# A change to a kernel

A Trainium2 kernel in raw Bass. Each change is traced through the code before it is run; then its result is given, and at the end why.

## The inputs

From the reference program:

~~~python
D_MODEL = 1024
BATCH = 1
SEQ = 256
DEPTH = 2
HEAD_DIM = 64
EPS = 1e-6
SWA_Q_HEADS = 8
SWA_KV_HEADS = 2
SWA_GROUP = SWA_Q_HEADS // SWA_KV_HEADS
WINDOW = 128
BLOCK = 128
SWA_WIDTH = SWA_Q_HEADS * HEAD_DIM
KV_WIDTH = SWA_KV_HEADS * HEAD_DIM
SSM_WIDTH = D_MODEL // 2
SSM_GROUP_CH = 16
SSM_GROUPS = SSM_WIDTH // SSM_GROUP_CH
SSM_STATE = 64
DT_MIN = 0.001
DT_MAX = 0.1
EVEN_IN = SWA_WIDTH + 2 * KV_WIDTH + SSM_WIDTH
EVEN_MIX = SWA_WIDTH + SSM_WIDTH
SB_HEADS = D_MODEL // HEAD_DIM
SB_WIDTH = SB_HEADS * HEAD_DIM
SB_BLOCK = 128
D_FF = -(-8 * D_MODEL // (3 * 256)) * 256
N_EVEN = (DEPTH + 1) // 2
N_ODD = DEPTH // 2
DEPTH_2 = 1
M_HEADS = 4
M_HEAD_DIM = 128
M_WIDTH = M_HEADS * M_HEAD_DIM
CONV_W = 4
CHUNK = 128
A_HEADS = 8
A_HEAD_DIM = 64
A_WIDTH = A_HEADS * A_HEAD_DIM
DIL_PATTERNS = ((128, 1), (512, 4), (2048, 16))
N_BUCKETS = 32
MAX_DISTANCE = 2048
MIX_WIDTH = M_WIDTH + A_WIDTH
IN_COLS = 3 * M_WIDTH + 2 * M_HEADS + 3 * A_WIDTH
PEER_HEADS = 8
def setup_inputs(seed=0):
    out = dict(first_inputs(seed))
    for name, value in second_inputs(seed + 1).items():
        if name != "x":
            out[name + "_2"] = value
    return out
def setup_inputs(seed=0):
    import zlib
    import numpy as np
    out = dict(_drawn_inputs(seed))
    spreads = {}
    factors = {'even_norm': 7.186,
     'q_norm': 8.0,
     'k_norm': 8.0,
     'sinks': 4.777,
     'ssm_a_re': 8.0,
     'ssm_b_re': 3.072,
     'ssm_b_im': 3.118,
     'ssm_c_re': 3.052,
     'ssm_c_im': 3.043,
     'ssm_b_glu': 8.0,
     'odd_norm': 4.078,
     'norm1_g_2': 4.67,
     'conv_b_2': 6.433,
     'ig_b_2': 200.0,
     'mh_norm_g_2': 8.0,
     'skip_m_2': 8.0,
     'qn_g_2': 8.0,
     'kn_g_2': 8.0,
     'norm2_g_2': 8.0,
     'w_query_2': 5.814,
     'sub_keys1_2': 5.986,
     'sub_keys2_2': 5.9,
     'expert_u_2': 6.449,
     'expert_v_2': 5.792}
    for name, (base, spread) in spreads.items():
        noise = np.random.default_rng([zlib.crc32(name.encode()), seed]).standard_normal(out[name].shape)
        drawn = base * np.exp(spread * noise) if base else spread * noise
        out[name] = __import__('jax').numpy.asarray(drawn.astype(out[name].dtype))
    for name, factor in factors.items():
        out[name] = (out[name] * factor).astype(out[name].dtype)
    return out
~~~

## The kernel

This version passes the check below. Parts that the changes do not touch are left out, as marked.

~~~python
from contextlib import ExitStack
import numpy as np
import concourse.bass as bass
from concourse import mybir
P = 128
D = 1024
T = 256
NT = T // P
KC = D // P
RING = 3
UNROLL = 2 * RING
FC = 2816 // P
HD = 64
SG = 16
LC = 4
NB = T // LC
NH = 8
MH = 4
PH = 8
# ... lines 20 to 22 left out
HALF = NE1 // 2
OWN_LOWS = HALF + 2
SHARED_LOWS = (33, 57)
# ... lines 26 to 60 left out
def strip_names():
# ... lines 62 to 81 left out
    names += [("peer", "q", j) for j in range(2 * PH)]
# ... lines 83 to 87 left out
CONST = {}
PARAM = {}
# ... lines 90 to 106 left out
def build(nc, A, out):
    with ExitStack() as ctx:
# ... lines 109 to 137 left out
        ps = ctx.enter_context(nc.psum_tensor("ps", [P, 8, 512], F32))
        def k(name, a=0, b=None):
            lo, hi = CONST[name]
            return const[:, lo + a:(hi if b is None else lo + b)]
        def prm(name, a=0, b=None):
            lo, hi = PARAM[name]
            return param[:, lo + a:(hi if b is None else lo + b)]
# ... lines 145 to 251 left out
        r_sc = L(2 * PH, NT, P)
        r_v = L(NT, 2 * PH, TOPK)
        r_i = L(NT, 2 * PH, TOPK)
        r_if = L(NT, 2 * PH, TOPK)
        r_c = L(2, 256)
        r_vc = L(NT, PH, TOPK)
        r_ic = L(NT, PH, TOPK)
        r_hl = L(2, NT * PH * TOPK)
        r_hlf = L(2, NT * PH * TOPK)
        r_e = L(3, NT * PH * TOPK)
        r_sum = L(1, NT * PH)
# ... lines 263 to 268 left out
        strip_done = sem("strip_done")
# ... lines 270 to 301 left out
        hT_low = sem("hT_low")
# ... lines 303 to 307 left out
        evac = sem("evac")
# ... lines 309 to 346 left out
        w_masked = sem("w_masked")
# ... lines 348 to 370 left out
        hm_used = sem("hm_used")
        ym_ready = sem("ym_ready")
        key_done = sem("key_done")
        key_out = sem("key_out")
        route_dve = sem("route_dve")
        route_act = sem("route_act")
        route_ready = sem("route_ready")
        eT_done = sem("eT_done")
        gelu_done = sem("gelu_done")
        up_half = sem("up_half")
        up_sum = sem("up_sum")
        first_ready = sem("first_ready")
        onehot_ready = sem("onehot_ready")
        spread = sem("spread")
        gate_free = sem("gate_free")
        act_chain = sem("act_chain")
        dve_chain = sem("dve_chain")
        pool_chain = sem("pool_chain")
        out_done = sem("out_done")
        block = ctx.enter_context(nc.Block())
        class Chain:
            def __init__(self, eng, s):
                self.eng, self.s, self.n = eng, s, 0
            def add(self, ins):
                self.n += 1
                ins.then_inc(self.s, 1)
            def wait(self):
                self.eng.wait_ge(self.s, self.n)
            def link(self, ins):
                self.add(ins)
                self.wait()
        def norm_at(i, c):
            bank = NORM_BANKS[i][c // 2]
            return ps[:, bank, (c % 2) * T:(c % 2 + 1) * T]
        def in_bank(n):
            return (6, 7, 0, 1, 2, 3)[n]
        def up_bank(e):
            return (4, 5, 2)[e % 3] if e < HALF else 5 - e % 2
        def by_head(bank, a):
            return ps[:, bank, a * P:(a + 1) * P].rearrange("p (g x) -> p g x", g=4)[:, :, 0:4].rearrange(
                "p g (h r) -> p h g r", h=2)
        def odd_bank(j, n):
            return (5, 7)[n] if j < 2 else 4 + n
        def z_bank(h):
            return h % 4 if h < 14 else 4 + h % 2
        def half_tiles(eng, first, step, left_out=0):
            with eng.Fori(0, HALF // UNROLL) as i:
                for u in range(UNROLL):
                    step(first + u, i)
            for e in range(HALF // UNROLL * UNROLL, HALF - left_out):
                step(first + e, None)
        def small_load(eng, name, dst, src):
            eng.dma_start(dst, src).then_inc(small_in[SMALL.index(name)], 16)
        def small_wait(eng, name):
            eng.wait_ge(small_in[SMALL.index(name)], 16 * SMALL_N[name])
        @block.sync
        def _(sp):
            tokens = A["x"].rearrange("b (a p) d -> p (b a) d", p=P)
            for a in range(NT):
                small_load(sp, "x%d" % a, x_s[:, a, :], tokens[:, a, :])
            for n in range(RING):
                sp.dma_start(ring[:, n, :], A["strips"][n]).then_inc(strip_landed[n], 16)
            small_load(sp, "ssm", e_BC.rearrange("p a b c d -> p (a b c d)"), A["ssm_bc"])
            small_load(sp, "ssm", e_B.rearrange("p a b c -> p (a b c)"), A["ssm_b"])
            small_load(sp, "const", const[:, N_FIRST:], A["const"][:, N_FIRST:])
            rounds = NS // RING
            with sp.Fori(1, rounds) as i:
                for j in range(RING):
                    sp.wait_ge(low_ready, RING * i + (j + 1 - RING))
                    sp.dma_start(ring[:, j, :], A["strips"][RING * i + j]).then_inc(strip_landed[j], 16)
            for n in range(rounds * RING, NS):
                sp.wait_ge(low_ready, n + 1 - RING)
                sp.dma_start(ring[:, n % RING, :], A["strips"][n]).then_inc(strip_landed[n % RING], 16)
            result = out.rearrange("b (a p) d -> p (b a) d", p=P)
            for a in range(NT):
                for b in range(2):
# ... lines 447 to 451 left out
        def _(pe):
# ... lines 453 to 530 left out
            nproj = [0]
            def proj_bank():
                m = nproj[0]
                nproj[0] += 1
                if m >= 2:
                    pe.wait_ge(evac, m - 1)
                return 4 + m % 2
            def proj_fm(name, fresh=None, x=hT):
                w = split(AT[name])
                strip_fm(ps[:, proj_bank(), 0:T], w, fresh, x)
# ... lines 541 to 580 left out
                            cols, tok = slice(c * T, (c + 1) * T), slice(a * P, (a + 1) * P)
                            o = ps[:, b, a * T:(a + 1) * T]
                            pe.matmul(o, hT_hi[:, 4 * half + c, tok], w[0][:, cols],
                                      start=half == 0 and a == 0 and c == 0, stop=False, skip_group_check=True)
                            pe.matmul(o, hT_lo[:, 4 * half + c, tok], w[0][:, cols], start=False, stop=False,
                                      skip_group_check=True)
                    low_halves(w)
                    for a in range(NT):
                        for c in range(4):
                            cols, tok = slice(c * T, (c + 1) * T), slice(a * P, (a + 1) * P)
                            mm = pe.matmul(ps[:, b, a * T:(a + 1) * T], hT_hi[:, 4 * half + c, tok], w[1][:, cols],
                                           start=False, stop=half == 1 and c == 3, skip_group_check=True)
                    mm.then_inc(strip_done, 1)
            def turn_x(i, a, b):
                pe.wait_ge(x_ready, 4 * (i - 1) + 2 * a + b + 1)
                for c in range(4 * b, 4 * b + 4):
                    mm = pe.transpose(norm_at(i, c)[:, a * P:(a + 1) * P], x_s[:, a, c * P:(c + 1) * P], ident)
                    if a == NT - 1:
                        mm.then_inc(turned, 1)
            def widen_scale(i):
                pe.wait_ge(diag_ready, NT * (i + 1))
                for a in range(NT):
                    mm = pe.matmul(ps[:, SCALE_BANK[i], a * P:(a + 1) * P], ones, scale_diag[:, a, :], start=True, stop=True)
                mm.then_inc(scale_wide, 1)
            def norm(i):
                if i in SCALED_OUT:
                    for b in range(2):
                        turn_x(i, NT - 1, b)
                    return
                for a in range(NT):
                    if i == 0:
                        small_wait(pe, "x%d" % a)
                    pe.wait_ge(diag_ready, NT * i + a + 1)
                    for c in range(KC):
                        mm = pe.matmul(norm_at(i, c)[:, a * P:(a + 1) * P], x_s[:, a, c * P:(c + 1) * P],
# ... lines 616 to 627 stand in the diff
                    low_halves(w)
                    for a in range(NT):
                        for b in range(2):
                            mm = times(a, b, hi, 1)
                    mm.then_inc(strip_done, 1)
                    return
                for b in range(2):
                    times(0, b, hi, 0)
                    times(0, b, lo, 0)
                low_halves(w)
                for b in range(2):
                    times(0, b, hi, 1, True).then_inc(part_done, 1)
                times(1, 0, hi, 0)
                times(1, 0, lo, 0)
                times(1, 0, hi, 1, True).then_inc(part_done, 1)
                if turn in SCALED_OUT:
                    turn_x(turn, 0, 0)
                times(1, 1, hi, 0)
                times(1, 1, lo, 0)
                times(1, 1, hi, 1, True).then_inc(strip_done, 1)
                if turn in SCALED_OUT:
                    turn_x(turn, 0, 1)
            def out_rows(i, name, ns, order=range(KC), slots=range(KC)):
                for n in ns:
# ... lines 652 to 658 stand in the diff
                        mm = pe.matmul(ps[:, bank, 16 * a:16 * a + 16], sq[:, c, a * P:(a + 1) * P],
                                       k("head_sel", 16 * c, 16 * c + 16), start=(c == 0), stop=(c == chunks - 1))
                mm.then_inc(sq_summed, 1)
            def head_rows(sq, bank):
                for c in range(8):
                    g = c % 4
                    mm = pe.matmul(ps[32 * g:32 * g + 32, bank, 0:T], k("pair_sel", 32 * (c // 4), 32 * (c // 4) + 32),
                                   sq[:, c, :], start=(c < 4), stop=(c >= 4), skip_group_check=True)
                mm.then_inc(sq_summed, 1)
            def heads_turned(sums, bank):
                for a in range(NT):
                    mm = pe.transpose(ps[:, bank, a * P:(a + 1) * P], sums[:, a * P:(a + 1) * P], ident)
                mm.then_inc(sq_turned, 1)
            def key_spread(head, first, chunks, bank):
                for c in range(chunks):
                    for a in range(NT):
                        for g in range(2):
                            at = first + 2 * c + g
                            wide = head[:, a, at:at + 1].broadcast_to([P, HD])
                            cols = (c % 2) * T + a * P
                            mm = pe.matmul(ps[g * HD:(g + 1) * HD, bank + c // 2, cols:cols + P], wide, ident,
                                           start=True, stop=True)
                mm.then_inc(rt_wide, 1)
            def attention(t, qk, heads, ns=range(NH)):
                pe.wait_ge(rt_used, t + 1)
                for n in ns:
                    jq, half, jk, vc = heads[n]
                    if n >= 4:
                        pe.wait_ge(score_out, NH * t + n - 3)
                    lo, hi = HD * half, HD * half + HD
                    pe.matmul(ps[:, n % 4, 0:P], qk[lo:hi, jq, 0:P], qk[lo:hi, jk, 0:P],
                              start=True, stop=True)
                    pe.matmul(ps[:, n % 4, P:3 * P], qk[lo:hi, jq, P:T], qk[lo:hi, jk, :],
                              start=True, stop=True).then_inc(score_done, 1)
            def even():
# ... lines 694 to 702 left out
                def block_in(js):
                    pe.wait_ge(in_ready, 2 * (LC - 1))
                    pe.wait_ge(evac, nproj[0])
                    for j in js:
                        for part in range(2):
                            for t in range(LC):
                                for q in range(4):
                                    lo, at = 32 * q, (2 * j + part) * NB
                                    m = (e_E[lo:lo + 32, part, LC - 2 - t, j, :] if t < LC - 1
                                         else e_B[lo:lo + 32, part, j, :])
                                    mm = pe.matmul(ps[:, 4 + q, at:at + NB], m, e_u[lo:lo + 32, j, t, :],
# ... lines 714 to 716 left out
                def values_turned():
                    pe.wait_ge(evac, nproj[0])
# ... lines 719 to 745 left out
                def y_state(j):
                    pe.wait_ge(back, j + 1)
                    for t in range(LC):
                        last = t == LC - 1
                        terms = ((0, 0, 0), (0, 1, 1), (1, 0, 1), (1, 1, 0)) if j < 2 else ((0, 0, 0), (1, 0, 1))
                        for n, (part, turn, of) in enumerate(terms):
                            for q in range(4):
                                m = e_F[:, part, 4 * j + q, 0 if last else t + 1, :]
                                y, h = y_at(j, t)[32 * q:32 * q + 32], e_turn[:, j % 2, turn, of, q * NB:(q + 1) * NB]
                                mm = pe.matmul(y if last else y[:, 1:NB], m, h if last else h[:, 0:NB - 1],
                                               start=last and n == 0, stop=(n == len(terms) - 1),
# ... lines 757 to 792 left out
                for j in range(1, 4):
                    proj_fm(("even", "q", j))
                proj_fm(("even", "u", 0))
                small_wait(pe, "const")
                small_wait(pe, "ssm")
                pe.wait_ge(evac, 5)
                head_sums(e_sq, 5, 1)
                proj_fm(("even", "u", 1))
                pe.wait_ge(rt_ready, 1)
                in_matrices()
                proj_fm(("even", "u", 2))
# ... lines 804 to 806 left out
                proj_fm(("even", "u", 3))
# ... lines 808 to 814 left out
                nproj[0] += 1
# ... lines 816 to 831 left out
            def mlp(n, name):
# ... lines 833 to 836 left out
                def down(strip, c, i=None):
                    w = split(strip, i)
                    pe.wait_ge(ff_ready, FC * n + c + 1 if i is None else 2 * i + (FC * n + c + 1))
                    first, last = i is None and c == 0, i is None and c == FC - 1
                    rows(w, a_hi[:, c % 2, :], a_lo[:, c % 2, :], first, last, 2 * n + 2 if last else None)
# ... lines 842 to 850 left out
                last = base + 2 + 3 * (FC - 2)
                gate_up(last, 4 + (FC - 1) % 2)
                down(last + 2, FC - 2)
                down(last + 3, FC - 1)
            def odd():
                def query_key(j, n, fresh=None):
                    strip_fm(ps[:, odd_bank(j, n), 0:T], split(AT[("odd", "qk"[n], j)]), fresh)
                    nproj[0] += 1
                def z(j):
                    pe.wait_ge(evac, nproj[0])
                    if j >= 2:
                        pe.wait_ge(w_masked, j - 1)
                    for h in (2 * j, 2 * j + 1):
                        lo = HD * (h % 2)
                        b = z_bank(h)
                        pe.matmul(ps[:, b, 0:T], o_kT[lo:lo + HD, j, 0:P], o_qT[lo:lo + HD, j, :],
                                  start=True, stop=True, skip_group_check=True)
                        mm = pe.matmul(ps[:, b, T:3 * P], o_kT[lo:lo + HD, j, P:T],
                                       o_qT[lo:lo + HD, j, P:T], start=False, stop=True,
                                       skip_group_check=True)
                    mm.then_inc(z_done, 1)
                def cum(j):
                    if j == 0:
                        pe.wait_ge(tri_ready, 1)
                    pe.wait_ge(sp_low, j + 1)
                    for h in (2 * j, 2 * j + 1):
                        b = z_bank(h)
                        for part in (o_sp_hi, o_sp_lo):
                            pe.matmul(ps[:, b, 0:3 * P], o_tri[:, :], part[:, h % 2, :], start=False, stop=False,
                                      skip_group_check=True)
                        mm = pe.matmul(ps[:, b, P:T], k("neg_ones"), o_sp[:, h % 4, T:3 * P],
                                       start=False, stop=True, skip_group_check=True)
                    mm.then_inc(cum_done, 1)
                def ov(j):
                    pe.wait_ge(w_ready, j + 1)
                    if j >= 2:
                        pe.wait_ge(ov_out, j - 1)
                    for h in (2 * j, 2 * j + 1):
                        o = ps[HD * (h % 2):HD * (h % 2) + HD, 6 + j % 2, 0:T]
                        pe.matmul(o, o_v[:, 0, h * HD:(h + 1) * HD], o_w[:, h % 4, 0:T], start=True,
                                  stop=False, skip_group_check=True)
                        mm = pe.matmul(o[:, P:T], o_v[:, 1, h * HD:(h + 1) * HD], o_w[:, h % 4, T:3 * P],
                                       start=False, stop=True, skip_group_check=True)
                    mm.then_inc(ov_done, 1)
                for j in range(KC):
                    if j == 5:
                        query_key(0, 0, 2)
                        query_key(0, 1)
                    if j == 6:
                        z(0)
                    values(j)
                    if j == 2:
                        widen_scale(2)
                nproj[0] += 4
                for n in range(2):
# ... lines 906 to 918 stand in the diff
                out_rows(1, "odd", range(2, 4))
                ov(7)
                out_rows(1, "odd", range(4, KC))
            def mix():
                proj_two([("mix", "qa", 0), ("mix", "qa", 1)], 4)
                widen_scale(4)
                proj_fm(("mix", "if", 0))
                for j in range(2, 4):
                    proj_fm(("mix", "qa", j))
                proj_fm(("mix", "ka", 0))
                proj_fm(("mix", "ka", 1))
                pe.wait_ge(rows_ready, 1)
                for n in range(3):
                    mm = pe.transpose(ps[:, 7, n * MH:(n + 1) * MH],
                                      m_row[0:MH, 7 if n == 2 else 3, (n % 2) * P:(n % 2 + 1) * P],
                                      ident[0:MH, 0:MH])
                mm.then_inc(cols_done, 1)
                def row_wide(h):
                    pe.matmul(ps[:, h, 0:T], k("head_row", h * P, (h + 1) * P)[0:MH], m_row[0:MH, 4, :],
                              start=True, stop=True).then_inc(bcast_done, 1)
                row_wide(0)
                proj_fm(("mix", "ka", 2))
                row_wide(1)
                row_wide(2)
                proj_fm(("mix", "ka", 3))
                row_wide(3)
                proj_fm(("mix", "u", 0))
                pe.wait_ge(evac, GATE_EVAC + 9)
                head_rows(m_sq, 6)
                proj_fm(("mix", "u", 1))
                pe.wait_ge(sq_out, 1)
                heads_turned(m_sums, 7)
                proj_fm(("mix", "u", 2))
                proj_fm(("mix", "u", 3))
                small_wait(pe, "mix")
# ... lines 954 to 966 left out
                proj_fm(("mix", "z", 0))
                proj_fm(("mix", "z", 1))
# ... lines 969 to 973 left out
                proj_fm(("mix", "z", 2))
                proj_fm(("mix", "z", 3))
                pe.wait_ge(evac, GATE_EVAC + 15)
# ... lines 977 to 1008 left out
                for h in range(MH):
                    pe.matmul(ps[:, 6 + h // 2, (h % 2) * T:(h % 2 + 1) * T],
                              k("head_row", h * P, (h + 1) * P)[0:MH], m_row[0:MH, 9, :], start=True,
                              stop=True).then_inc(hm_wide, 1)
                pe.wait_ge(evac, nproj[0])
                pe.wait_ge(pT_out, 2 * NH)
                for n, (jq, half, jk, vc) in enumerate(MIX_HEADS):
                    j = n // 2
                    o = ps[HD * half:HD * half + HD, 4 + j // 2, (j % 2) * T:(j % 2 + 1) * T]
                    pe.matmul(o, m_va[:, 0, vc:vc + HD], m_PT[:, n, 0:T], start=(j % 2 == 0), stop=False,
                              skip_group_check=True)
                    mm = pe.matmul(o[:, P:T], m_va[:, 1, vc:vc + HD], m_PT[:, n, T:3 * P], start=False,
                                   stop=True, skip_group_check=True)
                    if n % 2:
                        mm.then_inc(pv_done, 1)
                out_rows(2, "mix", range(KC))
            def peer():
                first = nproj[0]
                def key_scores(s):
                    pe.wait_ge(evac, first + s + 1)
                    if s >= 2:
                        pe.wait_ge(key_out, s - 1)
                    for a in range(NT):
                        mm = pe.matmul(ps[:, 2 + s % 2, a * P:(a + 1) * P],
                                       r_q[:, s % 2, a * P:(a + 1) * P],
                                       keys_s[:, s % 2, (s // 2) * P:(s // 2 + 1) * P],
                                       start=True, stop=True)
                    mm.then_inc(key_done, 1)
                proj_two([("peer", "q", 0), ("peer", "q", 1)], 5, r_x)
                widen_scale(5)
                for s in range(2, 2 * PH):
                    proj_fm(("peer", "q", s), None, r_x)
                    if s == 2:
                        small_wait(pe, "keys")
# ... lines 1043 to 1050 stand in the diff
                    behind = 3 if e < HALF else 2
                    if i is not None:
                        pe.wait_ge(up_sum, UNROLL * i + (e + 1 - behind))
                    elif e >= behind:
                        pe.wait_ge(up_sum, e + 1 - behind)
# ... lines 1056 to 1061 stand in the diff
                    pe.wait_ge(onehot_ready, count(1))
                    pe.wait_ge(gate_free, count(1))
                    for q in range(4):
                        for part in range(2):
                            mm = pe.matmul(ps[:, 6 + g % 2, q * HALF:(q + 1) * HALF],
                                           oh_second[:, g % 3, q * P:(q + 1) * P],
                                           oh_gate[:, g % 3, (2 * q + part) * HALF:(2 * q + part + 1) * HALF],
                                           start=(part == 0), stop=(part == 1))
                    mm.then_inc(spread, 1)
                for e in range(UNROLL):
                    up(e)
                with pe.Fori(1, HALF // UNROLL) as i:
                    for e in range(UNROLL):
                        up(e, i)
                rest = HALF // UNROLL * UNROLL
                for e in range(rest, HALF):
                    up(e)
                    if e == rest:
                        pe.wait_ge(route_ready, 1)
                        for n in range(3):
                            for a in range(NT):
                                mm = pe.transpose(ps[:, 6 + n // 2, (n % 2) * T + a * P:(n % 2) * T + (a + 1) * P],
                                                  xn[:, 0, n * T + a * P:n * T + (a + 1) * P], ident)
                        mm.then_inc(eT_done, 1)
                def pair_behind(half, e, i=None):
                    if e % 2:
                        scatter(half, e - 1, i)
                        scatter(half, e, i)
                def ahead(half, e):
                    if e % 2 == 0:
                        scatter(half, e)
                        scatter(half, e + 1)
                with pe.Fori(0, HALF // UNROLL) as i:
                    for u in range(UNROLL):
                        up(HALF + u, i)
# ... lines 1097 to 1101 left out
                def down(e, i=None):
                    w = split(base + e, i)
                    pe.wait_ge(ff_ready, 2 * FC + e + 1 if i is None else UNROLL * i + (2 * FC + e + 1))
                    rows(w, a_hi[:, e % 2, :], a_lo[:, e % 2, :], e == 0 and i is None, e == NE1 - 1)
# ... lines 1106 to 1123 left out
        def _(sc):
# ... lines 1125 to 1127 left out
            nproj = [0]
# ... lines 1129 to 1182 left out
            def out_of(name, dst, src=None, func=ACT.Copy, width=T, **kw):
                high_to(AT[name] + RING - 1)
                sc.wait_ge(strip_done, AT[name] + 1)
                b = 4 + nproj[0] % 2
                nproj[0] += 1
                sc.activation(dst, ps[:, b, 0:width] if src is None else src(b), func, **kw).then_inc(evac, 1)
            def out_of_pair(name, g, dst):
                high_to(AT[name + (2 * g + 1,)] + RING - 1)
                sc.wait_ge(strip_done, AT[name + (2 * g + 1,)] + 1)
                b = 4 + nproj[0] % 2
                nproj[0] += 1
# ... lines 1194 to 1196 left out
                ins.then_inc(evac, 1)
            def even():
                def in_wide_of(part):
                    sc.wait_ge(in_pow, part + 1)
                    for g in range(2):
                        rows, cols = slice(g * HD, (g + 1) * HD), slice(16 * g, 16 * g + 16)
                        sc.activation(e_X[rows, part, 1:LC, :, cols], e_Ec[rows, part],
                                      ACT.Copy).then_inc(in_wide, 1)
                def out_wide_of(part):
                    sc.wait_ge(out_pow, part + 1)
                    for g in range(2):
                        rows = slice(g * HD, (g + 1) * HD)
                        sc.activation(e_F[rows, part, :, :, 16 * g:16 * g + 16], e_Fc[rows, part],
                                      ACT.Copy).then_inc(out_ready, 1)
                def out_and_square(name, c):
                    high_to(AT[name] + RING - 1)
                    sc.wait_ge(strip_done, AT[name] + 1)
                    b = 4 + nproj[0] % 2
                    nproj[0] += 1
                    ch.add(sc.activation(e_qk[:, c, :], ps[:, b, 0:T], ACT.Copy))
                    sc.activation(e_sq[:, c, :], ps[:, b, 0:T], ACT.Square).then_inc(evac, 1)
# ... lines 1218 to 1234 left out
                for g in range(2):
                    rows, cols = slice(g * HD, (g + 1) * HD), slice(16 * g, 16 * g + 16)
                    for part in range(2):
                        sc.activation(e_X[rows, part, 0, :, cols], e_BC[rows, 0, part],
# ... lines 1239 to 1283 left out
                for q in range(4):
                    rows = slice(32 * q, 32 * q + 32)
                    sc.activation(e_K[rows, :, :, rows].rearrange("p a b c -> p (a b) c"),
                                  ps[rows, 0, 0:384].rearrange("p (a b) -> p a b", b=32),
                                  ACT.Copy).then_inc(lag_ready, 1)
                sc.wait_ge(strip_done, AT[("even", "v", 0)] + 1)
                sc.activation(e_qk[:, 0, :], ps[:, 2, 0:T], ACT.Copy).then_inc(evac, 1)
                nproj[0] += 1
# ... lines 1292 to 1350 left out
            def odd():
                def values_out():
                    sc.wait_ge(diag_ready, 2 * NT + NT)
                    for a in range(NT):
# ... lines 1355 to 1358 left out
                        for b in range(2):
                            sc.activation(o_v[:, a, 512 * b:512 * b + 512], ps[:, VALUE_BANKS[2 * a + b], :],
                                          ACT.Copy, scale=stat[:, 4 + a:5 + a]).then_inc(evac, 1)
                    nproj[0] += 4
# ... lines 1363 to 1369 left out
                def weights(j):
                    sc.wait_ge(w_masked, j + 1)
# ... lines 1372 to 1383 left out
                nproj[0] += 16
# ... lines 1385 to 1396 left out
            def mix():
                r = m_row[0:MH]
                def gates_in():
                    high_to(AT[("mix", "if", 0)] + RING - 1)
                    ch.add(sc.activation(stat[:, 7:8], k("eps"), ACT.Exp))
                    nproj[0] += 1
                    sc.wait_ge(evac, nproj[0])
# ... lines 1404 to 1411 left out
                def out_and_square(name, c):
                    high_to(AT[name] + RING - 1)
                    sc.wait_ge(strip_done, AT[name] + 1)
                    b = 4 + nproj[0] % 2
                    nproj[0] += 1
                    ch.add(sc.activation(m_qk[:, c, :], ps[:, b, 0:T], ACT.Copy))
                    sc.activation(m_sq[:, c, :], ps[:, b, 0:T], ACT.Square).then_inc(evac, 1)
# ... lines 1419 to 1455 left out
                nproj[0] += 4
                high_to(AT[("mix", "u", 3)] + RING - 1)
                sc.wait_ge(evac, nproj[0])
# ... lines 1459 to 1480 left out
                nproj[0] += 4
                high_to(AT[("mix", "z", 3)] + RING - 1)
                sc.wait_ge(evac, GATE_EVAC + 19)
# ... lines 1484 to 1494 left out
                    sc.wait_ge(pT_done, NH + n + 1)
                    sc.activation(m_PT[:, n, :], ps[:, n % 4, 0:3 * P], ACT.Copy).then_inc(pT_out, 1)
                sc.wait_ge(hm_mean, 1)
                sc.activation(r[:, 9, :], r[:, 9, :], ACT.Sqrt).then_inc(rt_ready, 1)
                out_of_pair(("mix", "va"), 1, m_va)
                high_to(AT[("mix", "out", 2)])
                for j in range(4):
                    sc.wait_ge(ym_ready, j + 1)
                    mix_split(2, m_mixT, [j])
                for j in range(4):
                    sc.wait_ge(pv_done, 4 + j // 2 * 2 + 2)
                    sc.activation(hT_hi[:, 4 + j, :], ps[:, 4 + j // 2, (j % 2) * T:(j % 2 + 1) * T],
                                  ACT.Copy).then_inc(mix_high, 1)
                high_to(AT[("mix", "out", 5)])
                sc.wait_ge(mix_low, 3 * KC)
                small_load(sc, "keys", keys_s.rearrange("p a b -> p (a b)"), A["keys"])
                high_to(AT[("mix", "out", 7)])
            def peer():
                def key_copy(s):
                    sc.wait_ge(key_done, s + 1)
                    for a in range(NT):
                        ins = sc.activation(r_sc[:, s, a, :], ps[:, 2 + s % 2, a * P:(a + 1) * P], ACT.Copy,
                                            scale=stat[:, 4 + a:5 + a])
                    ins.then_inc(key_out, 1)
                def scaled_high(b):
                    sc.wait_ge(x_scaled, b + 1)
                    for c in (2 * b, 2 * b + 1):
                        sc.activation(hT_hi[:, c, :], norm_at(5, c), ACT.Copy).then_inc(hT_high, 1)
                for s in range(2 * PH):
                    if s >= 2:
                        sc.wait_ge(key_done, s - 1)
                    out_of(("peer", "q", s), r_q[:, s % 2, :])
                    if s >= 2:
                        key_copy(s - 2)
# ... lines 1529 to 1537 stand in the diff
                        "p a t -> p (a t)")
                def gelu_of(e, i=None):
                    sc.wait_ge(up_sum, e + 1 if i is None else UNROLL * i + (e + 1))
                    sc.activation(one(e, i), one(e, i), ACT.Gelu).then_inc(gelu_done, 1)
                def rest_out(e, i=None):
                    n = base + e
                    sc.wait_ge(strip_done, n + 1 if i is None else UNROLL * i + (n + 1))
                    sc.activation(up_rest[e % 2], ps[:, up_bank(e), T:2 * T], ACT.Copy).then_inc(up_half, 1)
                def first_gelu(e, i=None):
                    high(base + e + RING - 1, i)
                    if e >= 2 or i is not None:
                        gelu_of(e - 2, i)
                    rest_out(e, i)
                for e in range(UNROLL):
                    first_gelu(e)
                with sc.Fori(1, EXP_AT) as i:
                    for e in range(UNROLL):
                        first_gelu(e, i)
                sc.wait_ge(route_dve, 1)
                f = r_e[:, 2, :]
                sc.activation(f, f, ACT.Exp).then_inc(route_act, 1)
                ch.add(sc.activation(stat[:, 7:8], k("eps"), ACT.Gelu))
                with sc.Fori(EXP_AT, HALF // UNROLL) as i:
                    for e in range(UNROLL):
                        first_gelu(e, i)
                for e in range(HALF // UNROLL * UNROLL, HALF):
                    first_gelu(e)
                gelu_of(HALF - 2)
                gelu_of(HALF - 1)
                def wide_gelu(e, i=None):
                    high(base + e + RING - 1, i)
                    if e > HALF or i is not None:
                        gelu_of(e - 1, i)
                    rest_out(e, i)
                sc.wait_ge(route_ready, 1)
# ... lines 1573 to 1608 left out
        def _(ve):
# ... lines 1610 to 1689 left out
            def invert(n, rows):
                ve.wait_ge(rt_ready, n)
                ve.reciprocal(rows, rows).then_inc(rs_ready, 1)
            def even():
# ... lines 1694 to 1781 left out
                def scores_in(g):
                    for n in range(4):
                        ve.wait_ge(score_done, 4 * g + n + 1)
                        for a, (lo, hi) in enumerate(((0, P), (P, 3 * P))):
                            ins = ve.scalar_tensor_tensor(out=e_S[g][:, n, lo:hi], in0=ps[:, n, lo:hi],
                                                          scalar=e_head[:, a, 4 * g + n:4 * g + n + 1],
                                                          in1=k("window_mask", lo, hi), op0=ALU.mult, op1=ALU.add)
# ... lines 1789 to 1793 left out
                    for part, (lo, hi) in enumerate(((0, P), (P, 3 * P))):
                        ch.add(ve.tensor_reduce(two(0)[:, part, :], e_S[g][:, :, lo:hi], AX, ALU.max))
# ... lines 1796 to 1809 left out
                def ssm(j):
# ... lines 1811 to 1818 left out
                    rows = slice(4 * j, 4 * j + 4)
                    both = [P, 2, 4 * NB]
                    cos, sin, m = (a[:, rows, :].rearrange("p a b -> p (a b)") for a in (e_cos, e_sin, e_m))
                    x = e_xin[:, :, rows, :].rearrange("p a c b -> p a (c b)")
# ... lines 1823 to 1834 left out
                    ins = tt(turn1, z, e_sins[:, :, rows, :].rearrange("p a b c -> p a (b c)"), ALU.mult)
# ... lines 1836 to 1935 left out
            def odd():
# ... lines 1937 to 1943 left out
                def project(j, parts=range(2)):
                    if j == 1:
                        ve.wait_ge(evac, FIRST + 2)
                    for n in parts:
                        name, dst = (("q", o_qT), ("k", o_kT))[n]
                        ve.wait_ge(strip_done, AT[("odd", name, j)] + 1)
                        ve.scalar_tensor_tensor(out=dst[:, j, :], in0=ps[:, odd_bank(j, n), 0:T],
                                                scalar=1.0 if n else HD ** -0.5, in1=scale_row, op0=ALU.mult,
                                                op1=ALU.mult).then_inc(evac, 1)
# ... lines 1953 to 1968 left out
                def weights(j):
# ... lines 1970 to 1972 left out
                    tt(o_w0[:, slots(j), :], bank_pair(j), bc(k("strict_mask"), 1, [P, 2, 3 * P]),
                       ALU.add).then_inc(w_masked, 1)
# ... lines 1975 to 2028 left out
            def mix():
# ... lines 2030 to 2033 left out
                def scaled_out(name, m, dst):
                    ve.wait_ge(strip_done, AT[name] + 1)
                    ve.wait_ge(evac, GATE_EVAC + m)
                    tt(dst, ps[:, 4 + m % 2, 0:T], scale_row, ALU.mult).then_inc(evac, 1)
# ... lines 2038 to 2048 left out
                ve.wait_ge(evac, GATE_EVAC + 2)
                ch.add(tt(r[:, 0, :], ps[0:MH, 4, 0:T], scale_row[0:MH], ALU.mult))
                ch.wait()
                tt(m_row[FG_AT:FG_AT + MH, 1, :], ps[FG_AT:FG_AT + MH, 4, 0:T], scale_row[FG_AT:FG_AT + MH],
                   ALU.mult).then_inc(evac, 1)
# ... lines 2054 to 2082 left out
                def conv(j):
                    ve.wait_ge(evac, GATE_EVAC + 9 + j + 1)
# ... lines 2085 to 2207 left out
            def peer():
# ... lines 2209 to 2235 left out
                for s in range(2 * PH):
# ... lines 2237 to 2252 left out
                n = NT * PH
# ... lines 2254 to 2273 left out
                big = [P, PH, TOPK, TOPK]
                tmp = keys_s.rearrange("p a b -> p (a b)").rearrange(
                    "p (h k i) -> p h k i", h=PH, k=TOPK)
                iota16 = k("iota", 0, TOPK).unsqueeze(1).unsqueeze(1).broadcast_to(big)
                for a in range(NT):
                    for part in range(2):
                        at = r_hlf[:, part, a * P:(a + 1) * P].rearrange("p (h k) -> p h k", h=PH)
                        keys = r_if[:, a, part:2 * PH:2, :]
                        beside(tt(tmp, at.unsqueeze(3).broadcast_to(big), iota16, ALU.is_equal))
                        beside(tt(tmp, tmp, keys.unsqueeze(2).broadcast_to(big), ALU.mult))
                        beside(ve.tensor_reduce(
                            r_e[:, part, a * P:(a + 1) * P].rearrange("p (h k) -> p h k", h=PH), tmp, AX,
# ... lines 2286 to 2310 left out
                def one_hot(half, g, i=None):
                    tok = slice(4 * g, 4 * g + 4) if i is None else bass.ds(4 * UNROLL * i + 4 * g, 4)
                    first, second, gate = [P, 4, HALF, 2], [P, 4, HALF, 2], [P, 8, HALF // 2, 2]
                    rows = oh_gate[:, g % 3]
                    tt(rows.rearrange("p (t c d) -> p t c d", t=4, d=2),
# ... lines 2316 to 2322 left out
                    rows = rows.rearrange("p (s c d) -> p s c d", s=8, d=2)
                    tt(rows, rows, bc(gate2[:, tok, :, :].rearrange("p t s d -> p (t s) d"), 2, gate),
# ... lines 2325 to 2417 left out
        def _(po):
# ... lines 2419 to 2423 left out
            def lows(first, last):
                for n in range(AT[first], AT[last] + 1):
# ... lines 2426 to 2443 left out
            for n in range(2 * PH):
                low(base + n)
            base = AT[("peer", "u", 0)]
            first, last = SHARED_LOWS
# ... lines 2448 to 2452 left out
            for e in range(first + 1, last, 2):
                po.wait_ge(low_ready, base + e)
                low(base + e)
            for e in range(last, -(-last // UNROLL) * UNROLL):
                low(base + e)
            with po.Fori(-(-last // UNROLL), OWN_LOWS // UNROLL) as i:
# ... lines 2459 to 2490 left out
def _layout(v):
    f = {n: np.asarray(a) for n, a in v.items()}
    strips = np.empty((NS, P, D), np.float32)
    def cols(w, at, rows=D):
        w = w[:, at]
        return w.reshape(rows // P, P, w.shape[1]).transpose(1, 0, 2).reshape(P, -1)
# ... lines 2497 to 2508 left out
    for j in range(8):
        rows = np.concatenate([HD * j + ar(HD), HD * (j + 4) + ar(HD)]) if j < 4 else P * j + ar(P)
        put(("even", "out", j), w[rows])
# ... lines 2512 to 2518 left out
    for j in range(8):
        put(("odd", "v", j), f["odd_w_in"][0][P * j:P * j + P, 2 * D:])
        for n, part in enumerate("qk"):
            put(("odd", part, j), cols(f["odd_w_in"][0], D * n + P * j + ar(P)))
    def put_pairs(name, w, first, n):
        for j in range(n):
            rows = D // 2 * (j % 2)
            put(name + (j,), cols(w[rows:rows + D // 2], first + T * (j // 2) + ar(T), D // 2))
# ... lines 2527 to 2530 left out
    for part, first in at.items():
# ... lines 2532 to 2537 left out
    for s in range(2 * PH):
        put(("peer", "q", s), cols(f["w_query_2"][0], P * s + ar(P)))
    u = f["expert_u_2"][0].reshape(NE1, P, KC, P)
    first = AT[("peer", "u", 0)]
    strips[first:first + NE1] = u.transpose(0, 3, 2, 1).reshape(NE1, P, D)
    first = AT[("peer", "v", 0)]
# ... lines 2544 to 2591 left out
~~~

## The check

Each version is built for the chip and then run in the instruction-level simulator with its race detector on. The run must end, and the outputs must be finite and agree with the reference within bounds. A version can fail by a data race, a semaphore race, a deadlock, NaN or inf, wrong values, a read of memory that it has not written, or a refusal by the build. The simulator fills memory that was never written with NaN and refuses most reads of bytes that still belong to an earlier tile.

## Change 1, to the kernel above

~~~diff
--- before.py
+++ after.py
@@ -616,12 +616,14 @@
                                        scale_diag[:, a, :], start=True, stop=True)
                         if a == NT - 1:
                             mm.then_inc(turned, 1)
-            def rows(w, hi, lo, first, last, turn=None):
+            def rows(w, hi, lo, first, last, turn=None, masked=None):
                 def times(a, b, x, part, stop=False):
                     return pe.matmul(ps[:, 2 * a + b, :], x[:, a * P:(a + 1) * P], w[part][:, b * 512:(b + 1) * 512],
                                      start=first and part == 0 and x is hi, stop=stop)
                 if not last:
-                    for a in range(NT):
+                    for a in range(NT) if masked is None else (1, 0):
+                        if masked is not None:
+                            pe.wait_ge(w_masked, masked - a)
                         for b in range(2):
                             times(a, b, hi, 0)
                             times(a, b, lo, 0)
@@ -652,7 +654,7 @@
                     j = order[n]
                     pe.wait_ge(mix_low, KC * i + n + 1)
                     rows(split(AT[(name, "out", j)]), hT_hi[:, slots[j], :], hT_lo[:, slots[j], :],
-                         n == 0, n == KC - 1, 2 * i + 1 if n == KC - 1 else None)
+                         n == 0, n == KC - 1, 2 * i + 1 if n == KC - 1 else None, 7 if name == "odd" and n == 0 else None)
             def head_sums(sq, chunks, bank):
                 for a in range(NT):
                     for c in range(chunks):
@@ -906,13 +908,22 @@
                     query_key(1, n)
                 cum(0)
                 z(1)
-                for j in range(2, 8):
+                for n in range(2):
+                    proj_fm(("odd", "qk"[n], 2))
+                z(2)
+                proj_fm(("odd", "q", 3))
+                ov(0)
+                cum(1)
+                proj_fm(("odd", "k", 3))
+                ov(1)
+                z(3)
+                cum(2)
+                for j in range(4, 8):
                     proj_fm(("odd", "q", j))
                     proj_fm(("odd", "k", j))
                     ov(j - 2)
                     z(j)
                     cum(j - 1)
-                pe.wait_ge(w_masked, 7)
                 out_rows(1, "odd", range(2))
                 ov(6)
                 cum(7)
@@ -1043,8 +1054,7 @@
                         pe.wait_ge(scale_ready, len(SCALED_OUT))
                     key_scores(s - 2)
                 key_scores(2 * PH - 2)
-                key_scores(2 * PH - 1)
-                pe.wait_ge(evac, nproj[0])
+                pe.wait_ge(evac, nproj[0] - 1)
                 base = AT[("peer", "u", 0)]
                 def up(e, i=None):
                     w = split(base + e, i)
@@ -1056,6 +1066,8 @@
                     if e == 2 and i is None:
                         pe.wait_ge(key_out, 2 * PH)
                     strip_wide(ps[:, up_bank(e), :], w, 6 if e == 0 and i is None else None)
+                    if e == 0 and i is None:
+                        key_scores(2 * PH - 1)
                 def scatter(half, g, i=None):
                     at = HALF * half + g
                     count = lambda v: at + v if i is None else UNROLL * i + (at + v)
@@ -1529,9 +1541,9 @@
                     if 2 <= s < 6:
                         scaled_high(s - 2)
                 key_copy(2 * PH - 2)
-                key_copy(2 * PH - 1)
                 base = AT[("peer", "u", 0)]
                 high_to(base + RING - 2)
+                key_copy(2 * PH - 1)
                 ch.add(sc.activation(stat[:, 7:8], k("eps"), ACT.Gelu))
                 def one(e, i):
                     return act[:, e, :] if i is None else act[:, bass.ds(UNROLL * i + e, 1), :].rearrange(
~~~

### Trace

1. Hunks in order.
 - `rows` gains `masked`. When it is set, the first half of a non-last strip runs a = 1 then a = 0, each behind `pe.wait_ge(w_masked, masked - a)`. Banks 2, 3, then 0, 1.
 - `out_rows` passes 7 for name "odd", n == 0.
 - `odd()`: j = 2 and 3 are unrolled in another PE order (banks 0-7, `evac`, `w_masked`, `cum_done`, `ov_done`, `z_done`). The plain `w_masked` 7 wait is removed.
 - `peer()` on PE: `key_scores(15)` moves behind `up(0)`'s matmuls, and the `evac` wait drops by one (banks 2-5).
 - `peer()` on ScalarE: `key_copy(15)` moves behind `high_to(base + RING - 2)`.

2. `rows`. With masked = 7 the waits are 7-1 = 6 for a = 1 and 7-0 = 7 for a = 0. `ps[:, 2 * a + b, :]` puts a = 1 in banks 2, 3 and a = 0 in banks 0, 1.
 The earlier users come from `z_bank(h)` = h % 4 for h < 14. Pair j = 5 has heads 10, 11 in banks 2, 3. Pair j = 6 has heads 12, 13 in banks 0, 1. Pair 7 has heads 14, 15 in banks 4, 5.
 VectorE reads pair j with `tt(o_w0[:, slots(j), :], bank_pair(j), ...).then_inc(w_masked, 1)`, so a count of 6 means pairs 0-5 are read and 7 means pair 6 is too. The split wait matches the banks exactly. The increment sits on the engine instruction itself, so it fires on completion, as the Trainium skill's PSUM page requires.

3. Do the remaining matmuls of that strip touch an unguarded bank? After `low_halves(w)` the loop is `for a in range(NT)`, a = 0 then 1, both behind wait 7 on the same queue. The flag `start=first and part == 0 and x is hi` falls on the first matmul of each bank whichever a comes first, so each bank is cleared once before its accumulation. For "odd", n == 0 occurs only in `out_rows(1, "odd", range(2))`. The later calls start at 2 and 4, and pass None. "even" and "mix" pass None as well.

4. Can wait 7 hang? `w_masked` 7 needs weights(6) on VectorE, which needs `cum(6)`. The last loop trip, j = 7, issues `cum(6)` before `out_rows`. `ov(6)` and `cum(7)` come after, as before, and only `w_masked` 8 needs `cum(7)`. The old wait stood at nearly the same point, so the prerequisites are the same ones.

5. `odd()` order. Old: q2 k2 ov0 z2 cum1 q3 k3 ov1 z3 cum2. New: q2 k2 z2 q3 ov0 cum1 k3 ov1 z3 cum2. The strips are still taken q2, k2, q3, k3, so the ring and `strip_done` counts do not move.
 Let E be `nproj[0]` after k2. `z(2)` waits `evac` E and `w_masked` 1 and writes heads 4, 5 in banks 0, 1. Pair 0 had those banks, and count 1 is its reader. q3 has m = E, waits E-1 (already met), and writes bank 4 + E%2. k3 has m = E+1, waits E (met), and takes the other bank. `odd_bank(j, n)` = 4 + n for j >= 2 makes E even, so q3 is in 4 and k3 in 5, which is where VectorE's `project(3)` looks.

6. Is any reuse exposed by z(2) preceding ov(0), or ov(0) following q3? `ov(0)` writes bank 6 and `ov(1)` bank 7. Bank 7 held k0 and k1, whose evacuation `z(2)`'s `evac` E already covers.
 For `o_sp[:, h % 4]`, pair 2 overwrites pair 0's slots, read by `cum(0)`. `cum(0)` precedes z(2) in both orders, and z(2) preceded `cum(1)` in the old order as well. For `o_w[:, h % 4]`, pair 2's weights overwrite pair 0's. They need `cum(2)`, which follows `ov(0)` and `ov(1)` on the queue both before and after. `cum(1)` accumulates into banks 2, 3 opened by z(1). Nothing between writes there, since z(2) uses 0, 1 and q3 uses 4. The bits it needs stay set.

7. Deadlock in that order? The new edges are: z(2) and q3 no longer wait behind ov(0), while ov(0) and cum(1) now wait behind them.
 z(2) needs `project(2)` on VectorE, which needs q2, k2. q3 needs its strip's high and low halves. A cycle would arise if VectorE evacuated ov(0) before `project(2)`, or if ScalarE made q3's high half only after weights(1), which needs cum(1). Those orders are in left-out lines (1363-1383, 1975-2028). The printed idiom `high_to(... + RING - 1)` runs two strips ahead, which speaks against the second. z(3) has the same PE work before it as it had. This stays an unclosed risk without a printed line showing a fault.

8. `peer()` on PE. `nproj[0]` = first + 16. The wait is now first + 15, which `key_scores(14)` already demands through `evac, first + s + 1`. `up(0)` writes `up_bank(0)` = 4. Does query 15 still sit in bank 4?
 ScalarE reads it at 4 + nproj % 2. Query 15 is m = first + 15, so it is in bank 5 if first is even. `odd` ends even (step 5, plus twelve projections). In mix the gate strip, third in its order, is read from `ps[0:MH, 4, 0:T]`, which agrees with an even base. The rest of mix's count is partly left out (954-966, 977-1008), so first's parity is not fully printed. Mix's projections come in pairs or fours apart from that one gate strip, so an unseen odd count must restore it.

9. That last remark can be tested further. `scaled_out` uses bank 4 + m % 2 with `GATE_EVAC + m`, and the wait before the sums is `GATE_EVAC + 9`. After u, 13 are counted. PE's 15 and ScalarE's 19 after `nproj[0] += 4` put two more before z, or similar, and leave 19, odd. `out_of_pair(("mix", "va"), 1, m_va)` after that adds one, giving 20. That is even if nothing else is counted, so query 15 is in bank 5 and `up(0)` in bank 4 is disjoint from ScalarE's read.

10. After `up(0)`, `key_scores(15)` waits `evac` first + 16. Only then does `up(1)` write bank 5, so the stronger wait removed earlier returns exactly before the bank that needs it. `key_scores(15)` writes bank 3 behind `key_out` 14, which is `key_copy(13)`, that bank's last reader. `r_q` slot 1 holds query 15 by then. `up(2)` takes bank 2 behind `key_out` 16. Key 14 in bank 2 is untouched by `up(0)`.

11. ScalarE. `out_of(("peer","q",15))` already calls `high_to(AT + 2)`, which is base + 1 when u follows q, so the high halves for `up(0)` do not sit behind `key_copy(15)`. The moved copy now also follows `high_to(base + 1)`, and that call is what keeps `up(0)` from waiting on key 15.
 `key_copy(15)` waits `key_done` 16, given after `up(0)`. `first_gelu(0)` follows it, and `up(2)`'s base + 2 high half lies there. PE needs nothing from it before `key_scores(15)`. No cycle appears. `up(0)`'s low half comes from Pool, whose loop does not read keys in the printed lines. The `strip_wide` argument 6 waits on lines not printed.

12. `keys_s` is reused by VectorE as `tmp` in routing. The selections themselves are in left-out lines. The printed code places it after `for s in range(2 * PH)`, whose selections need the scores that `key_copy(15)` writes, so key 15's matmul has read `keys_s`. `up_rest` writes follow `key_copy(15)` on ScalarE's strict FIFO.

13. Weighing. No printed line yields a certain fault. The riskiest new access is `up(0)` in bank 4 while query 15 is still being read, closed by bank 5 for that query and by `key_scores(15)`'s `evac` wait ahead of `up(1)`. The residual risk is a hang from the reordered `odd()` against unseen VectorE and ScalarE orders. The forecast is a pass, with deadlock the likeliest alternative.

Verdict before the run: it passes the check (chance of passing: 75 in 100).

### Result

The version failed with a data race.

~~~text
PsumBankConflict: PSUM bank conflict (core 0): Activation READ(ps) and the earlier PE WRITE(ps) both use PSUM bank 4, partitions 0-31, and nothing orders them: the earlier instruction is PE instruction #4853 and engine Activation is only synchronized with PE instructions through #4843.
Prior Instruction I-4309 :  PE Matmult wait:S[hT_low]>=56 out=[dt.float32@ps_set+2048:[[4096, 128], [1, 512]]] in=[dt.float32r@hT_set+3584:[[4096, 128], [1, 512]], dt.float32r@w_hi_set+2944:[[3072, 128], [1, 128]]] start_tensor_calc=False stop_tensor_calc=False tile_size=(128, 128) tile_position=(0, 0) 
Current Instruction I-6750 : ACT Activation wait:S[strip_done]>=233 out=[dt.float32@arena_set+22272:[[32768, 128], [1, 256]]] in=[dt.float32@ps_set+2048:[[4096, 128], [1, 256]], 0, 1, 0] func=ActivationFunctionType.Copy  update:S[evac]++1
~~~

## Trying a fix

The message pairs ScalarE's 256-column Copy from bank 4, waiting for `strip_done` 233, with PE's earlier 512-column matmul into bank 4, waiting for `hT_low` 56. The shapes and the argument 6 fit `out_of` of query 15 and `up(0)`. In `out_of`, bank 4 means an even count, so `first` is odd: query 15 is in bank 4 and query 14 in bank 5. Steps 8 and 9 took the opposite parity. `pe.wait_ge(evac, nproj[0] - 1)` covers query 14 only, yet `up_bank(0)` is 4; ScalarE knows PE only through #4843, before #4853. The repair must give `up(0)` the bank already evacuated. Restoring the full wait would lose the overlap sought. Exchanging 4 and 5 throughout `up_bank` keeps it, and `key_scores(15)` waits for query 15 before `up(1)` takes bank 4.

~~~diff
--- before.py
+++ after.py
@@ -406,5 +406,5 @@
             return (6, 7, 0, 1, 2, 3)[n]
         def up_bank(e):
-            return (4, 5, 2)[e % 3] if e < HALF else 5 - e % 2
+            return (5, 4, 2)[e % 3] if e < HALF else 4 + e % 2
         def by_head(bank, a):
             return ps[:, bank, a * P:(a + 1) * P].rearrange("p (g x) -> p g x", g=4)[:, :, 0:4].rearrange(
~~~

`up(0)` now writes bank 5 behind `evac` first + 15, and `up(1)` writes bank 4 behind first + 16. Both halves exchange the same two banks, so every reuse distance, including the one at `HALF`, stays as it was; bank 2 and all counts stay. `rest_out` follows through `up_bank`. The risk is a left-out VectorE line that names bank 4 or 5 directly, or a second fault that this one hid. A pass is likely. Chance of passing: 86 in 100.

The patched version passed the check.

The pass confirms that exchanging banks 4 and 5 in `up_bank` cures the race; the patched version was not run on a chip. No order is added, and the early `up(0)`, the lowered `evac` wait and the late `key_scores(15)` and `key_copy(15)` all stay. Both halves are relabelled alike, so nothing is given up. The change's other hunks passed only together with this one, so the run proves none of them alone.

## Why change 1 failed

Before the next write to an alternating bank, something must order the read of the item that the bank still holds, and here the `evac` wait was meant to do that. Before the change, `pe.wait_ge(evac, nproj[0])` covered query 15 and `key_scores(15)` stood in front of `up(0)`, so either bank was free.

The fault is real on a chip. If `up(0)` writes first, ScalarE reads its sums in place of query 15. If the two meet, the Trainium skill's PSUM page says a TensorE write against a ScalarE read in one bank and quadrant at the same time raises `PSUM_COLLISION`, and the read mostly gets wrong data. This was not run there.

The trace in hindsight. Steps 8 and 9 found the right place and settled the parity wrongly. Step 8 assumed that an unseen odd count "must restore it". Step 9 took 19, added one for `out_of_pair(("mix", "va"), 1, m_va)`, and hedged with "if nothing else is counted".

The total follows from printed sizes. `IN_COLS` is 3080: 8 gate columns and 3072 others. The strips qa, ka, u and z, four each, take 16 × 128 = 2048; `put_pairs` uses 256 columns a pair, so 1024 remain for four pairs. That is 16 + 4 + 1 = 21 evacuations, if the left-out lines count each projection once and nothing else. Mix starts even, as the gate strip, third, is read from bank 4, so first is odd. The message agrees: it has query 15 in bank 4.

Step 10's statement that the stronger wait returns before the bank that needs it is false for the failing version: that bank is `up(0)`'s. Step 8's twelve projections are q2 to k7; counted from the E of step 5, which is taken after k2, only ten remain, with the same parity. Step 13 repeats the error: neither bank 5 nor the `evac` wait ahead of `up(1)` closes the access of `up(0)`.

Two smaller slips did not decide the result. Step 7 says that `cum(1)` now waits behind z(2), but step 5's old order already has z2 before cum1; only q3 is new in front of it. Step 11 credits the call `high_to(base + RING - 2)` with keeping `up(0)` from waiting on key 15, but by its own first sentence the call inside `out_of` for query 15 had already reached base + 1.

To carry over. When a wait before a reused alternating PSUM bank is lowered by one, compute which bank the still unevacuated item holds, counting every step of the running index, and compare it with the next write's bank. If they are the same, something else must order the read before that write.
